# A change to a kernel

A Trainium2 kernel in Tile. Each change is traced through the code before it is run; then its result is given, and at the end why.

## The inputs

From the reference program:

~~~python
D_MODEL = 1024
BATCH = 1
SEQ = 512
DEPTH = 1
D_MIX = 2 * D_MODEL
N_GROUPS_MIX = 4
GROUP_W = D_MIX // N_GROUPS_MIX
HEAD_DIM = 64
Q_BLOCK = 128
EPS = 1e-6
NEG_INF = -1e30
TINY = 1e-30
FOX_HEADS = GROUP_W // HEAD_DIM
FOX_F_BIAS_INIT = 2.0
SSM_HEADS = GROUP_W // HEAD_DIM
SSM_STATE = 128
SSM_GROUPS = 2
SSM_CONV = 4
SSM_CHUNK = 128
SSM_CONV_DIM = GROUP_W + 2 * SSM_GROUPS * SSM_STATE
DT_MIN = 1e-3
DT_MAX = 1e-1
NSA_HEADS = GROUP_W // HEAD_DIM
NSA_KV_HEADS = 2
NSA_REP = NSA_HEADS // NSA_KV_HEADS
NSA_KV_W = NSA_KV_HEADS * HEAD_DIM
CMP_BLOCK = 32
CMP_STRIDE = 16
CMP_HIDDEN = 2 * HEAD_DIM
SEL_BLOCK = 64
SEL_TOPK = 16
WINDOW = 512
SEL_FORCE = 1e9
MEM_TOKENS = 256
MEM_HEADS = 4
MEM_HEAD_DIM = GROUP_W // MEM_HEADS
REL_BUCKETS = 32
REL_MAX_DIST = 128
FOX_COLS = 4 * GROUP_W + FOX_HEADS
SSM_COLS = GROUP_W + SSM_CONV_DIM + SSM_HEADS
NSA_COLS = 2 * GROUP_W + 6 * NSA_KV_W + 3 * NSA_HEADS
MEM_COLS = 2 * GROUP_W
_drawn_inputs = setup_inputs
def setup_inputs(seed: int = 0) -> dict:
    key = jax.random.key(seed)
    ks = jax.random.split(key, 20)
    f32 = jnp.float32
    def nrm(k, shape, scale):
        return scale * jax.random.normal(k, shape, f32)
    dt = jnp.exp(jax.random.uniform(ks[7], (DEPTH, SSM_HEADS), f32, math.log(DT_MIN), math.log(DT_MAX)))
    return {
        'x': nrm(ks[0], (BATCH, SEQ, D_MODEL), 1.0),
        'mem': nrm(ks[1], (BATCH, MEM_TOKENS, D_MODEL), 1.0),
        'norm_g': 1.0 + nrm(ks[2], (DEPTH, D_MODEL), 0.02),
        'w_in': nrm(ks[3], (DEPTH, D_MODEL, IN_COLS), D_MODEL ** -0.5),
        'fox_f_bias': FOX_F_BIAS_INIT + nrm(ks[4], (DEPTH, FOX_HEADS), 0.5),
        'ssm_conv_w': nrm(ks[5], (DEPTH, SSM_CONV, SSM_CONV_DIM), SSM_CONV ** -0.5),
        'ssm_conv_b': nrm(ks[6], (DEPTH, SSM_CONV_DIM), 0.02),
        'ssm_dt_bias': dt + jnp.log(-jnp.expm1(-dt)),
        'ssm_a_log': jnp.log(jax.random.uniform(ks[8], (DEPTH, SSM_HEADS), f32, 1.0, 16.0)),
        'ssm_d': 1.0 + nrm(ks[9], (DEPTH, SSM_HEADS), 0.1),
        'ssm_norm_g': 1.0 + nrm(ks[10], (DEPTH, GROUP_W), 0.02),
        'nsa_cmp_pe': nrm(ks[11], (DEPTH, 2, CMP_BLOCK, HEAD_DIM), 0.02),
        'nsa_cmp_w1': nrm(ks[12], (DEPTH, 2, CMP_BLOCK * HEAD_DIM, CMP_HIDDEN), (CMP_BLOCK * HEAD_DIM) ** -0.5),
        'nsa_cmp_w2': nrm(ks[13], (DEPTH, 2, CMP_HIDDEN, HEAD_DIM), CMP_HIDDEN ** -0.5),
        'rel_bias_table': nrm(ks[14], (REL_BUCKETS, NSA_HEADS), 0.5),
        'mem_norm_g': 1.0 + nrm(ks[15], (DEPTH, D_MODEL), 0.02),
        'w_mem_kv': nrm(ks[16], (DEPTH, D_MODEL, 2 * GROUP_W), D_MODEL ** -0.5),
        'w_out': nrm(ks[17], (DEPTH, D_MIX, D_MODEL), D_MIX ** -0.5),
        'final_norm_g': 1.0 + nrm(ks[18], (D_MODEL,), 0.02),
    }
def setup_inputs(seed=0):
    import zlib
    import numpy as np
    out = dict(_drawn_inputs(seed))
    spreads = {}
    factors = {'norm_g': 4.187,
     'ssm_conv_b': 30.344,
     'ssm_norm_g': 47.416,
     'nsa_cmp_pe': 37.022,
     'rel_bias_table': 3.498,
     'mem_norm_g': 8.0,
     'final_norm_g': 8.477,
     'ssm_d': 8.0}
    for name, (base, spread) in spreads.items():
        noise = np.random.default_rng([zlib.crc32(name.encode()), seed]).standard_normal(out[name].shape)
        drawn = base * np.exp(spread * noise) if base else spread * noise
        out[name] = __import__('jax').numpy.asarray(drawn.astype(out[name].dtype))
    for name, factor in factors.items():
        out[name] = (out[name] * factor).astype(out[name].dtype)
    return out
~~~

## The kernel

This version passes the check below. Parts that the changes do not touch are left out, as marked.

~~~python
import math
from contextlib import ExitStack
import numpy as np
import concourse.bass as bass
import concourse.tile as tile
from concourse import mybir
from concourse._compat import with_exitstack
FT = mybir.dt.float32
FR = mybir.dt.float32r
BF = mybir.dt.bfloat16
AF = mybir.ActivationFunctionType
OP = mybir.AluOpType
S, D, M = 512, 1024, 256
KT = D // 128
BIG = 1e30
EPS = 1e-6
BTW = 528
RVW = 656
WARM = 14
QF, QM, QN, QS = 70e3, 50e3, 130e3, 8e3
FOX, SSM, NSA, MEM = 0, 2056, 3600, 5416
ORDER = (
    [("bv", i) for i in range(4)] + [("bc", i) for i in range(3)]
    + [("fq", 0), ("fk", 0), ("fq", 1), ("fk", 1), ("fg", 0), ("fq", 2), ("fk", 2), ("fg", 1),
       ("fq", 3), ("fk", 3), ("fg", 2), ("fg", 3)]
    + [("mk", i) for i in range(4)] + [("mv", i) for i in range(4)] + [("mq", 0)]
    + [("mq", 1), ("mg", 0), ("mq", 2), ("mg", 1), ("mq", 3), ("mg", 2), ("mg", 3)]
    + [("kc", 0), ("vc", 0), ("ks", 0), ("kw", 0), ("nq", 0)]
    + [("nq", 1), ("ng", 0), ("wo0", 0), ("wo0", 1), ("wo0", 2), ("wo0", 3), ("wo3", 0), ("wo3", 1), ("nq", 2), ("ng", 1), ("wo3", 2), ("wo3", 3), ("nq", 3),
       ("ng", 2), ("ng", 3)]
    + [("xb", i) for i in range(8)]
    + [("z", i) for i in range(4)]
    + [("wo2", i) for i in range(4)]
    + [("wo1", i) for i in range(4)]
)
class Sched:
    def __init__(self, ready):
        self.ready = ready
        self.todo = []
        self.done = set()
        self.clock = 0.0
        self.vec = 0.0
        self.spent = 0.0
    def add(self, key, gen):
        self.todo.append((key, gen))
    def fill(self, force=False):
        if not self.todo or not (force or self.ready(self.todo[0][0])):
            return False
        key, gen = self.todo[0]
# ... lines 50 to 53 left out
        except StopIteration:
            self.todo.pop(0)
            self.done.add(key)
        return True
    def need(self, key):
        while key not in self.done:
            self.fill(True)
    def wait(self, lat):
        t = self.clock + lat
        while self.clock < t:
            if not self.fill():
                self.clock = t
    def ran(self, pe, vec, lat):
        self.clock += pe
        self.vec = max(self.vec, self.clock) + vec
        return self.vec + lat
    def pipeline(self, steps, stages, depth, weight, quota):
        n = len(stages)
        at = [0] * n
        due = {}
        total = sum(weight(x) for x in steps)
        base, seen = self.spent, 0.0
        while at[-1] < len(steps):
            best = None
            for k in range(n - 1, -1, -1):
                i = at[k]
                if i >= len(steps) or (k and i >= at[k - 1]) or (k == 0 and i - at[-1] >= depth):
                    continue
                t = due.get((k, i), 0.0)
                if t <= self.clock:
                    best = (t, k, i)
                    break
                if best is None or t < best[0]:
                    best = (t, k, i)
            t, k, i = best
            if t > self.clock:
                if self.fill():
                    continue
                self.clock = t
            if k == 0:
                while self.spent - base < quota * seen / total and self.fill():
                    pass
                seen += weight(steps[i])
            r = stages[k](steps[i])
            due[k + 1, i] = self.ran(*r)
            at[k] += 1
@with_exitstack
def block_kernel(ctx, tc, I, out, dbg=None):
    nc = tc.nc
    V, A, P, T = nc.vector, nc.scalar, nc.gpsimd, nc.tensor
    NG = 52
    sb = ctx.enter_context(tc.tile_pool(name="sb", bufs=1))
    ps = ctx.enter_context(tc.tile_pool(name="ps", bufs=8, space=bass.MemoryType.PSUM))
    dr = ctx.enter_context(tc.tile_pool(name="dr", bufs=1, space=bass.MemoryType.DRAM))
    ctx.enter_context(tc.manual_schedule())
    def G(name, dt=FT, w=512, p=128):
        return sb.tile([p, w], dt, name=name, tag="g", bufs=NG)
    def B4(name, shape, dt=FT):
        return sb.tile(shape, dt, name=name, tag="b4", bufs=8)
    def C1(name, shape, dt=FT):
        return sb.tile(shape, dt, name=name)
    def SM(name, w):
        return sb.tile([128, w], FT, name=name, tag="sm", bufs=20)
    def MD(name, w):
        return sb.tile([128, w], FT, name=name, tag="md", bufs=6)
    def PS(name):
        return ps.tile([128, 512], FT, name=name, tag="ps", bufs=8)
    raw, wh, wl, state = {}, {}, {}, {"load": 0, "split": 0, "next": 0}
    def load(n):
        while state["load"] < min(n, len(ORDER)):
            i = state["load"]
            raw[i] = sb.tile([128, 1024], FT, name="raw", bufs=2)
            nc.sync.dma_start(out=raw[i], in_=I["wst"][i])
            state["load"] += 1
    def split(n):
        while state["split"] < min(n, len(ORDER)):
            i = state["split"]
            load(i + 1)
            wh[i] = sb.tile([128, 1024], FR, name="wh", bufs=4)
            wl[i] = sb.tile([128, 1024], FR, name="wl", bufs=4)
            A.activation(wh[i], raw[i], AF.Copy)
            P.tensor_tensor(out=wl[i], in0=raw[i], in1=wh[i].bitcast(FT), op=OP.subtract)
            del raw[i]
            state["split"] += 1
    def get(key):
        i = state["next"]
        assert ORDER[i] == key, (ORDER[i], key)
        state["next"] += 1
        split(i + 3)
        load(i + 5)
        return wh.pop(i), wl.pop(i)
    vec = C1("vec", [128, 120])
    nc.sync.dma_start(out=vec, in_=I["vec"])
    xt = [G(f"xt{k}") for k in range(KT)]
    for k in range(KT):
        nc.sync.dma_start(out=xt[k], in_=I["xT"][:, k, :])
        if k in (0, 2):
            load(k // 2 + 1)
    xn = [B4("xn", [128, D]) for t in range(4)]
    for t in range(4):
        nc.sync.dma_start(out=xn[t], in_=I["xn"][t])
    cst = C1("cst", [128, 788])
    nc.sync.dma_start(out=cst, in_=I["cst"])
    ident, U, cmask, ind = cst[:, 0:128], cst[:, 128:256], cst[:, 256:768], cst[:, 768:776]
    m4, cgi = cst[0:64, 776:780], cst[0:64, 780:788]
    v_ng, v_mg = vec[:, 0:8], vec[:, 8:16]
    v_cw, v_cb = vec[:, 16:48], vec[:, 48:56]
    v_d, v_sg = vec[:, 56:60], vec[:, 60:64]
    v_pe = vec[:, 64:96]
    v_fd, v_al = vec[:, 96:112], vec[:, 112:120]
# ... lines 164 to 167 left out
    def rsq(src, n, scale, name):
        v = SM(name + "v", n)
        V.tensor_scalar(out=v, in0=src, scalar1=scale, scalar2=EPS, op0=OP.mult, op1=OP.add)
        r = SM(name + "r", n)
        P.tensor_tensor(out=r, in0=v, in1=nhalf[:, :n], op=OP.pow)
        return r
    def bcast_rows(p, r, n, c0=0):
        for t in range(n):
            T.matmul(p[:, t * 128:(t + 1) * 128], r[:, c0 + t:c0 + t + 1].to_broadcast([128, 128]), ident,
                     start=True, stop=True)
    def three(out_, a, b, first, last, n):
        pairs = ((a[0], b[0]), (a[0], b[1]), (a[1], b[0]))
        for i, (x, y) in enumerate(pairs):
            T.matmul(out_, x, y, start=first and i == 0, stop=last and i == 2)
    warm = G("warm", BF)
    V.memset(warm, 0.0)
    pw = PS("pw")
    for i in range(WARM):
        T.matmul(pw, warm[:, :128], warm, start=True, stop=True)
    fv = [G(f"fv{t}") for t in range(4)]
    nv = C1("nv", [128, 4, 296])
    uh, ul, hh, hl = [], [], [], []
    for k in range(KT):
        uh.append(G("uh", FR))
        A.activation(uh[k], xt[k], AF.Copy, scale=v_ng[:, k:k + 1])
        ul.append(G("ul", FR))
        V.scalar_tensor_tensor(out=ul[k], in0=xt[k], scalar=v_ng[:, k:k + 1], in1=uh[k].bitcast(FT),
                               op0=OP.mult, op1=OP.subtract)
        if k % 2:
            split(min(k // 2 + 1, 2))
    ss = SM("ss", 4)
    for t in range(4):
        A.activation(xn[t], xn[t], AF.Square, accum_out=ss[:, t:t + 1])
    rx = rsq(ss, 4, 1.0 / D, "rx")
    def proj_b(name, n, per, width):
        pb = [PS("pb") for t in range(4)]
        for i in range(n):
            h_, l_ = get((name, i))
            ks_ = range(i * per, min((i + 1) * per, KT))
            for x, w_ in (("h", h_), ("l", l_)):
                for k in ks_:
                    cs = slice((k - i * per) * width, (k - i * per + 1) * width)
                    for t in range(4):
                        tk = slice(t * 128, (t + 1) * 128)
                        if x == "h":
                            T.matmul(pb[t][:, :width], uh[k][:, tk], w_[:, cs], start=k == 0, stop=False)
                            T.matmul(pb[t][:, :width], ul[k][:, tk], w_[:, cs], start=False, stop=False)
                        else:
                            T.matmul(pb[t][:, :width], uh[k][:, tk], w_[:, cs], start=False, stop=k == KT - 1)
            if name == "bc" and i == 0:
                norm_x()
        return pb
    def norm_x():
        pr = PS("pr")
        bcast_rows(pr, rx, 4)
        for k in range(KT):
            V.scalar_tensor_tensor(out=xt[k], in0=xt[k], scalar=v_ng[:, k:k + 1], in1=pr, op0=OP.mult, op1=OP.mult)
            hh.append(G("hh", FR))
            A.activation(hh[k], xt[k], AF.Copy)
            hl.append(G("hl", FR))
            P.tensor_tensor(out=hl[k], in0=xt[k], in1=hh[k].bitcast(FT), op=OP.subtract)
    def scaled(t, out_, in_):
        if t % 2:
            A.activation(out_, in_, AF.Copy, scale=rx[:, t:t + 1])
        else:
            V.tensor_scalar(out=out_, in0=in_, scalar1=rx[:, t:t + 1], scalar2=None, op0=OP.mult)
    pb = proj_b("bv", 4, 2, 512)
    for t in range(4):
        scaled(t, fv[t], pb[t])
    mt = [G("mt") for _ in range(4)]
    for i in range(4):
        nc.sync.dma_start(out=mt[i].rearrange("p (k m) -> p k m", k=2), in_=I["memT"][:, 2 * i:2 * i + 2, :])
    mn = [B4("mn", [128, D]) for _ in range(2)]
    for t in range(2):
        nc.sync.dma_start(out=mn[t], in_=I["mn"][t])
    pb = proj_b("bc", 3, 3, 296)
    for t in range(4):
        scaled(t, nv[:, t, :], pb[t][:, :296])
    o_hl = {}
    def ready(key):
        return not key[0].startswith("wo") or (int(key[0][2]), 3) in o_hl
    bg = Sched(ready)
    R = {}
    def tile_a(key, sink, h=None, width=512):
        h_, l_ = get(key)
        p = PS("pj")
        hi, lo = h if h else (hh, hl)
        for k in range(KT):
            cs = slice(k * 128, (k + 1) * 128)
            three(p[:, :width], (h_[:, cs], l_[:, cs]), (hi[k], lo[k]), k == 0, k == KT - 1, width)
            yield 3 * 0.43 * width
        sink(p[:, :width], key)
    def s_split(scale, width=512):
        def sink(p, key):
            if width == 512:
                hi, lo = G("qh", FR), G("ql", FR)
            else:
                t = G("qh", FR)
                hi, lo = t[:, :width], t[:, width:2 * width]
            if scale == 1.0:
                A.copy(out=hi, in_=p)
                V.tensor_tensor(out=lo, in0=p, in1=hi.bitcast(FT), op=OP.subtract)
            else:
                A.activation(hi, p, AF.Copy, scale=scale)
                V.scalar_tensor_tensor(out=lo, in0=p, scalar=scale, in1=hi.bitcast(FT), op0=OP.mult, op1=OP.subtract)
            R[key] = (hi, lo)
        return sink
    def s_q(p, key):
        L = [G("L", FR) for _ in range(2)]
# ... lines 277 to 284 left out
    def split_k(p, Rs, lo, cs, scale):
        for a in range(2):
            x, y = slice(64 * a, 64 * a + 64), slice(64 - 64 * a, 128 - 64 * a)
            A.activation(Rs[a][x, cs], p[x], AF.Copy, scale=scale)
        for a in range(2):
            x, y = slice(64 * a, 64 * a + 64), slice(64 - 64 * a, 128 - 64 * a)
            V.scalar_tensor_tensor(out=lo[x, cs], in0=p[x], scalar=scale, in1=Rs[a][x, cs].bitcast(FT),
                                   op0=OP.mult, op1=OP.subtract)
            V.tensor_scalar(out=Rs[a][y, cs], in0=p[x], scalar1=scale, scalar2=None, op0=OP.mult)
    def s_k(p, key):
        Rs, lo = [G("Rk", FR) for _ in range(2)], G("Rl", FR)
        split_k(p, Rs, lo, slice(0, 512), 1.0)
        R[key] = (Rs, lo)
    def qk(p, L, Rs, lo, a, qs, cs, start=True):
        hs = slice(64 * a, 64 * a + 64)
        T.matmul(p, L[a][:, qs], Rs[a][:, cs], start=start, stop=False)
        T.matmul(p, L[a][hs, qs], lo[hs, cs], start=False, stop=True)
    def s_gate(p, key):
        g = G("sg")
        A.activation(g, p, AF.Tanh, scale=0.5)
        V.scalar_tensor_tensor(out=g, in0=g, scalar=1.0, in1=p, op0=OP.add, op1=OP.mult)
        R[key] = g
    def put_o(mixer, j, o):
        hi, lo = G("oh", FR), G("ol", FR)
        A.copy(out=hi, in_=o)
        P.tensor_tensor(out=lo, in0=o, in1=hi.bitcast(FT), op=OP.subtract)
        o_hl[mixer, j] = (hi, lo)
    acc = []
    def load_acc():
        for t in range(4):
            acc.append(sb.tile([128, D], FT, name="acc", tag="b4", bufs=8))
            nc.sync.dma_start(out=acc[t], in_=I["xn"][t])
# ... lines 317 to 330 left out
    adders = {
        "fq": lambda k: tile_a(k, s_q),
        "fk": lambda k: tile_a(k, s_k),
        "fg": lambda k: tile_a(k, s_gate),
        "nq": lambda k: tile_a(k, s_q),
        "ng": lambda k: tile_a(k, s_gate),
        "z": lambda k: tile_a(k, s_gate),
        "mq": lambda k: tile_a(k, s_split(-(128 ** -0.5))),
        "mg": lambda k: tile_a(k, s_gate),
        "wo0": lambda k: out_proj(0, k[1]),
        "wo1": lambda k: out_proj(1, k[1]),
        "wo2": lambda k: out_proj(2, k[1]),
        "wo3": lambda k: out_proj(3, k[1]),
    }
    sp = C1("sp", [128, 4, 16])
    dA = C1("dA", [128, 32])
    gat = C1("gat", [128, 4, 24])
    def smalls():
        y = SM("y", 64).rearrange("p (t c) -> p t c", t=4)
        V.tensor_tensor(out=y, in0=nv[:, :, 256:272], in1=v_fd[:, None, :].to_broadcast([128, 4, 16]), op=OP.add)
        V.tensor_scalar(out=y[:, :, 0:8], in0=y[:, :, 0:8], scalar1=-1.0, scalar2=None, op0=OP.mult)
        e = SM("e", 64).rearrange("p (t c) -> p t c", t=4)
        V.scalar_tensor_tensor(out=e, in0=y, scalar=-1.0, in1=y, op0=OP.mult, op1=OP.max)
        A.activation(e, e, AF.Exp, scale=-1.0)
        z = SM("z", 64).rearrange("p (t c) -> p t c", t=4)
        V.tensor_scalar(out=z, in0=e, scalar1=2.0, scalar2=None, op0=OP.add)
        V.reciprocal(z, z)
        V.tensor_tensor(out=z, in0=z, in1=e, op=OP.mult)
        z2 = SM("z2", 64).rearrange("p (t c) -> p t c", t=4)
        V.tensor_tensor(out=z2, in0=z, in1=z, op=OP.mult)
        V.tensor_scalar(out=e, in0=z2, scalar1=1.0 / 17, scalar2=None, op0=OP.mult)
        for n in (15, 13, 11, 9, 7, 5, 3):
            V.scalar_tensor_tensor(out=e, in0=e, scalar=1.0 / n, in1=z2, op0=OP.add, op1=OP.mult)
        V.scalar_tensor_tensor(out=e, in0=e, scalar=1.0, in1=z, op0=OP.add, op1=OP.mult)
        V.tensor_scalar(out=y, in0=y, scalar1=0.0, scalar2=None, op0=OP.max)
        V.scalar_tensor_tensor(out=sp, in0=e, scalar=2.0, in1=y, op0=OP.mult, op1=OP.add)
        for i in range(4):
            V.tensor_copy(out=s4f.rearrange("p (t c) -> p t c", t=4)[:, :, 32 * i:32 * i + 8], in_=sp[:, :, 0:8])
        ea = SM("ea", 8)
        A.activation(ea, v_al, AF.Exp)
        V.scalar_tensor_tensor(out=dA.rearrange("p (t h) -> p t h", t=4), in0=sp[:, :, 8:16], scalar=-1.0,
                               in1=ea[:, None, :].to_broadcast([128, 4, 8]), op0=OP.mult, op1=OP.mult)
        A.activation(gat, nv[:, :, 272:296], AF.Tanh, scale=0.5)
        V.tensor_scalar(out=gat, in0=gat, scalar1=1.0, scalar2=0.5, op0=OP.add, op1=OP.mult)
    s4f = G("s4")
    P.memset(s4f, 0.0)
    def fox_bias():
        s4 = s4f.rearrange("p (t c) -> p t c", t=4)
        p = PS("pd")
        for t in range(4):
            for u in range(t + 1):
                T.matmul(p[:, t * 128:(t + 1) * 128], s4[:, u, :], U if u == t else ones, start=u == 0, stop=u == t)
        cr = G("cr", FR)
        A.activation(cr, p, AF.Copy, scale=-1.0)
        for r in (slice(32, 64), slice(96, 128)):
            V.scalar_tensor_tensor(out=cr[r], in0=p[r], scalar=-1.0, in1=cr[r].bitcast(FT),
                                   op0=OP.mult, op1=OP.subtract)
        sel = B4("sel", [128, 8, 128], FR)
        V.tensor_copy(out=sel, in_=ind[:, :, None].to_broadcast([128, 8, 128]))
        return cr, sel
    def softmax_neg(p, w, mask, nm, sm_, name):
        t = G(name, FT, w) if w > 64 else SM(name, w)
        V.tensor_tensor_reduce(out=t, in0=p, in1=mask, scale=1.0, scalar=BIG / 10, op0=OP.add, op1=OP.min, accum_out=nm)
        A.activation(t, t, AF.Exp, scale=-1.0, bias=nm, accum_out=sm_)
        return t
    evac_turn = [0]
    def evac(out_, in_):
        evac_turn[0] += 1
        if evac_turn[0] % 2:
            A.copy(out=out_, in_=in_)
        else:
            V.tensor_copy(out=out_, in_=in_)
    def transposes(blocks, pts):
# ... lines 404 to 414 left out
    def fox():
        st = {}
        def s1(s):
            j, b = s
            if b == 0:
                bg.need(("fk", j))
            if b >= 2 and j < 3:
                bg.need((("fq", "fk")[b - 2], j + 1))
            L = R["fq", j]
            Rs, lo = R["fk", j]
            w = (b + 1) * 128
            qs = slice(b * 128, (b + 1) * 128)
# ... lines 427 to 436 left out
            for a in range(2):
                V.tensor_scalar(out=pr[a], in0=pr[a], scalar1=rs[:, a:a + 1], scalar2=None, op0=OP.mult)
            st[s] = pr
            return 6 * max(107, 0.42 * w), 4.0 * w + 250, 1.4 * w + 2000
        def s2(s):
            j, b = s
            pr = st[s]
            pts = []
            transposes([pr[a][:, k * 128:(k + 1) * 128] for a in range(2) for k in range(b + 1)], pts)
            st[s] = pts
            return 218 * (b + 1), 300 * (b + 1), 1500
        def s3(s):
            j, b = s
            pts = st.pop(s)
            if b == 0:
                st["o"] = PS("pO")
            o = st["o"]
            for k in range(b + 1):
                for a in range(2):
                    T.matmul(o[64 * a:64 * a + 64, b * 128:(b + 1) * 128],
                             fv[k][:, (2 * j + a) * 64:(2 * j + a + 1) * 64], pts[a * (b + 1) + k],
                             start=k == 0, stop=k == b)
            if b == 3:
                bg.need(("fg", j))
                of = G("of")
                V.scalar_tensor_tensor(out=of, in0=o, scalar=0.5, in1=R.pop(("fg", j)), op0=OP.mult, op1=OP.mult)
                put_o(0, j, of)
                del R["fq", j], R["fk", j]
            return 274 * (b + 1), 0, 0
        bg.pipeline([(j, b) for j in range(4) for b in range(4)], [s1, s2, s3], 4,
                    lambda s: s[1] + 2, QF)
    rv = dr.tile([8, RVW], FT, name="rv")
    rows = [[dr.tile([128, RVW], FT, name=f"rows{j}_{a}") for a in range(2)] for j in range(4)]
    oneh = B4("oneh", [33, RVW])
    nc.sync.dma_start(out=oneh, in_=I["onehot"])
    tb = C1("tb", [33, 8])
    nc.sync.dma_start(out=tb[0:32], in_=I["rel"])
    V.memset(tb[32:33], -BIG)
    w2 = C1("w2", [128, 2, 64])
    nc.sync.dma_start(out=w2, in_=I["w2"])
    w1 = []
    def load_w1():
        for j in range(2):
            w1.append([B4("w1", [128, 8, 128]) for _ in range(2)])
            for h in range(2):
                nc.sync.dma_start(out=w1[j][h], in_=I["w1"][j, :, h * 8:(h + 1) * 8, :])
    def rel_bias():
        sbv = G("rvs", FT, 512), G("rvt", FT, 512)
        for i in range(2):
            p = PS("prv")
            cs = slice(i * 328, (i + 1) * 328)
            T.matmul(p[:8, :328], tb, oneh[:, cs], start=True, stop=True)
            A.activation(sbv[i][:8, :328], p[:8, :328], AF.Copy, scale=-1.0)
            nc.sync.dma_start(out=rv[:, cs], in_=sbv[i][:8, :328])
        for j in range(4):
            for a in range(2):
                src = rv[4 * a + j:4 * a + j + 1, :]
                nc.sync.dma_start(out=rows[j][a], in_=bass.AP(tensor=src.tensor, offset=src.offset,
                                                              ap=[[0, 128], [1, RVW]]))
            yield 0
    def bias_tile(j):
        t = B4("bt", [128, 2, BTW])
        for a in range(2):
            src = rows[j][a]
            nc.sync.dma_start(out=t[:, a, :], in_=bass.AP(tensor=src.tensor, offset=src.offset + 127,
                                                          ap=[[RVW - 1, 128], [1, BTW]]))
        return t
    kcx = [C1("kx0", [128, 544], FR), C1("kx1", [128, 544], FR)], C1("kxl", [128, 544], FR)
    vcm = C1("vcm", [32, 128])
    def s_ks(p, key):
        split_k(p, kcx[0], kcx[1], slice(32, 544), 1.0)
    xst = {}
    def s_kv(p, key):
        t = G("kv")
        A.copy(out=t, in_=p)
        x = B4("xst", [128, 2, 512])
        V.tensor_copy(out=x[0:64, 0, :], in_=t[0:64])
        V.tensor_copy(out=x[64:128, 1, 0:511], in_=t[64:128, 1:512])
        nc.sync.dma_start(out=x[64:128, 0, 0:511], in_=t[0:64, 1:512])
        nc.sync.dma_start(out=x[0:64, 1, :], in_=t[64:128, :])
        xst[key[0]] = x
    def compress():
        bg.need(("kc", 0))
        bg.need(("vc", 0))
        for x in (kcx[0][0], kcx[0][1], kcx[1]):
            V.memset(x[:, 0:32].bitcast(FT), 0.0)
        V.memset(vcm, 0.0)
        xp, ps_ = [], []
        for j, nm in ((0, "kc"), (1, "vc")):
            x = xst.pop(nm)
            xp.append(B4("xp", [128, 16, 62]))
            for c2 in range(2):
                for g in range(2):
                    P.tensor_tensor(
                        out=xp[j][:, c2 * 8:(c2 + 1) * 8, g * 31:(g + 1) * 31],
                        in0=bass.AP(tensor=x.tensor, offset=x.offset + g * 512 + c2 * 16,
                                    ap=[x.ap[0], [2, 8], [16, 31]]),
                        in1=v_pe[:, j * 16 + c2 * 8:j * 16 + c2 * 8 + 8, None].to_broadcast([128, 8, 31]), op=OP.add)
        bg.wait(5000)
        for j in range(2):
            p = PS("pcm")
            for i in range(16):
                T.matmul(p[:, :62], w1[j][i // 8][:, i % 8, :], xp[j][:, i, :], start=i == 0, stop=i == 15)
            th = SM("th", 62)
            A.activation(th, p[:, :62], AF.Tanh, scale=0.5)
            V.scalar_tensor_tensor(out=th, in0=th, scalar=1.0, in1=p[:, :62], op0=OP.add, op1=OP.mult)
            ps_.append(th)
        bg.wait(1000)
        q = PS("pcq")
        for g in range(2):
            T.matmul(q[64 * g:64 * g + 64, :31], w2[:, 0, :], ps_[0][:, g * 31:(g + 1) * 31], start=True, stop=True)
        split_k(q[:, :31], kcx[0], kcx[1], slice(0, 31), 0.5)
        q = PS("pcq")
        for g in range(2):
            T.matmul(q[:31, g * 64:(g + 1) * 64], ps_[1][:, g * 31:(g + 1) * 31], w2[:, 1, :], start=True, stop=True)
        A.activation(vcm[0:31], q[:31, :128], AF.Copy, scale=0.5)
    def nsa():
        st, bts = {}, {}
        def s1(s):
# ... lines 556 to 567 left out
            L = R["nq", j]
# ... lines 569 to 593 left out
            pcp = SM("pcp", 32)
            V.memset(pcp, 0.0) if nc_ < 32 else None
            V.tensor_scalar(out=pcp[:, :nc_], in0=tc_, scalar1=rs[:, 0:1], scalar2=None, op0=OP.mult)
            V.tensor_scalar(out=ts, in0=ts, scalar1=rs[:, 1:2], scalar2=None, op0=OP.mult)
            V.tensor_scalar(out=tw, in0=tw, scalar1=rs[:, 2:3], scalar2=None, op0=OP.mult)
            st[s] = (pcp, ts, tw)
            return 4 * max(107, 0.42 * w) + (214 if b == 3 else 30), 4.0 * w + 700, 1.4 * w + 2500
        def s2(s):
            j, b, a = s
            pcp, ts, tw = st[s]
            pts = []
            blocks = [t[:, k * 128:(k + 1) * 128] for t in (ts, tw) for k in range(b + 1)]
# ... lines 606 to 609 left out
            evac(ct[:32], p[:32, :128])
            st[s] = (pts, ct)
            return 218 * (b + 1) + 109, 300 * (b + 1), 2000
        def s3(s):
            j, b, a = s
            if a == 0:
                return 0, 0, 0
            if b == 0:
                st["o"] = PS("pO")
            o = st["o"]
            pa = [st.pop((j, b, x)) for x in range(2)]
            os_ = [o[64 * x:64 * x + 64, b * 128:(b + 1) * 128] for x in range(2)]
            for x in range(2):
                T.matmul(os_[x], vcm[:, x * 64:(x + 1) * 64], pa[x][1][:32], start=True, stop=False)
            for br in range(2):
                for k in range(b + 1):
                    for x in range(2):
                        T.matmul(os_[x], nv[:, k, br * 128 + x * 64:br * 128 + x * 64 + 64], pa[x][0][br * (b + 1) + k],
                                 start=False, stop=br == 1 and k == b)
            if b == 3:
                bg.need(("ng", j))
                of = G("of")
                V.scalar_tensor_tensor(out=of, in0=o, scalar=0.5, in1=R.pop(("ng", j)), op0=OP.mult, op1=OP.mult)
                put_o(2, j, of)
                del R["nq", j]
            return 548 * (b + 1) + 274, 0, 0
        bg.pipeline([(j, b, a) for j in range(4) for b in range(4) for a in range(2)], [s1, s2, s3], 4,
                    lambda s: s[1] + 2, QN)
    xs = {}
    def s_conv(p, key):
        i = key[1]
        cb = sb.tile([128, 516], FT, name="cb", bufs=2)
        y = G("xs")
        V.memset(cb[:, 0:3], 0.0)
        A.copy(out=cb[:, 3:515], in_=p)
        A.activation(y, p, AF.Identity, scale=cwh[:, i * 4 + 3:i * 4 + 4], bias=cbh[:, i:i + 1])
        for k in range(3):
            V.scalar_tensor_tensor(out=y, in0=cb[:, k:k + 512], scalar=cwh[:, i * 4 + k:i * 4 + k + 1], in1=y,
                                   op0=OP.mult, op1=OP.add)
        th = G("th")
        A.activation(th, y, AF.Tanh)
        V.scalar_tensor_tensor(out=y, in0=th, scalar=1.0, in1=y, op0=OP.add, op1=OP.mult)
        xs[i] = y
    cwh = C1("cwh", [128, 32])
    V.tensor_scalar(out=cwh, in0=v_cw, scalar1=0.5, scalar2=None, op0=OP.mult)
    cbh = C1("cbh", [128, 8])
    V.tensor_scalar(out=cbh, in0=v_cb, scalar1=0.5, scalar2=None, op0=OP.mult)
    umask = C1("umask", [128, 128])
    V.tensor_scalar(out=umask, in0=U, scalar1=BIG, scalar2=-BIG, op0=OP.mult, op1=OP.add)
    def ssm_pre():
        pa = PS("pa")
        T.matmul(pa[:, 0:32], U, dA, start=True, stop=True)
        T.matmul(pa[:, 32:64], ones, dA, start=True, stop=True)
        nacs, dte, decR = (C1(n, [128, 32]) for n in ("nacs", "dte", "decR"))
        V.tensor_scalar(out=nacs, in0=pa[:, 0:32], scalar1=-1.0, scalar2=None, op0=OP.mult)
        V.tensor_tensor(out=dte, in0=pa[:, 32:64], in1=nacs, op=OP.add)
        A.activation(dte, dte, AF.Exp)
        A.activation(decR, pa[:, 32:64], AF.Exp)
        dA2 = SM("dA2", 64)
        V.tensor_copy(out=dA2[:, 0:32], in_=dA)
        V.tensor_copy(out=dA2[:, 32:64], in_=dA)
        pa = PS("pa")
        T.matmul(pa[:64, :128], dA2, U, start=True, stop=True)
        ar = sb.tile([64, 128], FR, name="ar", tag="md", bufs=6)
        A.copy(out=ar, in_=pa[:64, :128])
        V.tensor_tensor(out=ar[32:64], in0=pa[32:64, :128], in1=ar[32:64].bitcast(FT), op=OP.subtract)
        bd = G("bd", FR)
        V.tensor_tensor(out=bd[:64].rearrange("p (i l) -> p i l", i=4),
                        in0=ar.bitcast(FT)[:, None, :].to_broadcast([64, 4, 128]),
                        in1=m4[:, :, None].to_broadcast([64, 4, 128]), op=OP.mult)
        cgs = B4("cgs", [64, 8, 128], FR)
        V.tensor_copy(out=cgs, in_=cgi[:, :, None].to_broadcast([64, 8, 128]))
        return nacs, dte, decR, bd, cgs
    def ssm():
        for i in range(8):
            bg.need(("xb", i))
        def hb(t, c):
            return t[:, c * 8:(c + 1) * 8, None].to_broadcast([128, 8, 64])
        dtv = SM("dtv", 32)
        V.tensor_copy(out=dtv.rearrange("p (t h) -> p t h", t=4), in_=sp[:, :, 8:16])
        y = [G("ys") for _ in range(4)]
        prev = None
        st = {}
        def s1(c):
            ck = slice(c * 128, (c + 1) * 128)
            prs = []
            for g in range(2):
                pr = PS("pR")
# ... lines 698 to 710 left out
            for g in range(2):
                pr = prs[g]
                m = G("m")
                V.tensor_tensor(out=m.rearrange("p (h l) -> p h l", h=4), in0=pr.rearrange("p (h l) -> p h l", h=4),
                                in1=umask[:, None, :].to_broadcast([128, 4, 128]), op=OP.add)
                mt.append(m)
                if c:
# ... lines 718 to 730 left out
            for g in range(2):
                m = mt[g]
                for i in range(4):
                    h = c * 8 + g * 4 + i
                    A.activation(m[:, i * 128:(i + 1) * 128], m[:, i * 128:(i + 1) * 128], AF.Exp, bias=nacs[:, h:h + 1])
                mv = m.rearrange("p (h l) -> p h l", h=4)
                V.tensor_tensor(out=mv, in0=mv, in1=pg[:, None, g * 128:(g + 1) * 128].to_broadcast([128, 4, 128]),
                                op=OP.mult)
                if c:
                    ev = ce[g].rearrange("p (h l) -> p h l", h=4)
                    P.tensor_tensor(out=ev, in0=ev, in1=xs[6 + g][:, None, ck].to_broadcast([128, 4, 128]), op=OP.mult)
            st[c] = (xdt, mt, ce, bt, xde)
            return 1800, 3200, 2500
        def s2(c):
            nonlocal prev
            xdt, mt, ce, bt, xde = st[c]
            old = prev
            if c < 3:
                pst = PS("pst")
                for g in range(2):
                    T.matmul(pst[:, g * 256:(g + 1) * 256], bt[:, g * 128:(g + 1) * 128], xde[:, g * 256:(g + 1) * 256],
                             start=True, stop=True)
                new = G("prev")
                if c == 0:
                    V.tensor_copy(out=new, in_=pst)
                else:
                    nvw = new.rearrange("p (h d) -> p h d", h=8)
                    V.tensor_tensor(out=nvw, in0=prev.rearrange("p (h d) -> p h d", h=8), in1=hb(decR, c), op=OP.mult)
                    V.tensor_tensor(out=new, in0=new, in1=pst, op=OP.add)
                prev = new
            st[c] = (xdt, mt, ce, old)
            return 860, 0, 0
        def s3(c):
            ck = slice(c * 128, (c + 1) * 128)
            xdt, mt, ce, old = st.pop(c)
            po = PS("pY")
            for j in range(4):
                for a in range(2):
                    h = 2 * j + a
                    T.matmul(po[64 * a:64 * a + 64, j * 128:(j + 1) * 128], xdt[:, h * 64:(h + 1) * 64],
                             mt[j // 2][:, (h % 4) * 128:(h % 4 + 1) * 128], start=True, stop=c == 0)
                if c:
                    for a in range(2):
                        h = 2 * j + a
                        T.matmul(po[64 * a:64 * a + 64, j * 128:(j + 1) * 128], old[:, h * 64:(h + 1) * 64],
                                 ce[j // 2][:, (h % 4) * 128:(h % 4 + 1) * 128], start=False, stop=True)
            for j in range(4):
                V.scalar_tensor_tensor(out=y[j][:, ck], in0=xs[j][:, ck], scalar=v_d[:, j:j + 1],
                                       in1=po[:, j * 128:(j + 1) * 128], op0=OP.mult, op1=OP.add)
            return 2200, 900, 0
        bg.pipeline(list(range(4)), [s1, s2, s3], 2, lambda s: 1, QS)
        sqs = []
        for j in range(4):
            bg.need(("z", j))
            V.scalar_tensor_tensor(out=y[j], in0=y[j], scalar=0.5, in1=R.pop(("z", j)), op0=OP.mult, op1=OP.mult)
            sqs.append(G("sq"))
            A.activation(sqs[j], y[j], AF.Square)
            if j % 2:
                P.tensor_tensor(out=sqs[j], in0=sqs[j], in1=sqs[j - 1], op=OP.add)
        bg.wait(5000)
        pn = PS("pn")
        for g in range(2):
# ... lines 793 to 796 left out
        r = rsq(pn[:, 0:8], 8, 1.0 / 256, "rs")
        bg.wait(1800)
        for g in range(2):
            pr = PS("prs")
# ... lines 801 to 806 left out
    def mem_r():
        ms = SM("ms", 2)
        for t in range(2):
            A.activation(mn[t], mn[t], AF.Square, accum_out=ms[:, t:t + 1])
        return rsq(ms, 2, 1.0 / D, "rm")
    def prep_mem(r):
        pr = PS("prm")
        bcast_rows(pr, r, 2)
        for i in range(4):
            hi, lo = G("mh", FR), G("ml", FR)
            for k in range(2):
                cs = slice(k * 256, (k + 1) * 256)
                V.scalar_tensor_tensor(out=mt[i][:, cs], in0=mt[i][:, cs], scalar=v_mg[:, 2 * i + k:2 * i + k + 1],
                                       in1=pr[:, :256], op0=OP.mult, op1=OP.mult)
            A.copy(out=hi, in_=mt[i])
            P.tensor_tensor(out=lo, in0=mt[i], in1=hi.bitcast(FT), op=OP.subtract)
            for k in range(2):
                mh.append(hi[:, k * 256:(k + 1) * 256])
                ml.append(lo[:, k * 256:(k + 1) * 256])
            yield 0
    def mem_v():
        p = [PS("pmv") for _ in range(2)]
        mvt = [G("mv") for _ in range(2)]
        for i in range(4):
            h_, l_ = get(("mv", i))
            for k2 in range(2):
                k = 2 * i + k2
                cs = slice(k2 * 512, (k2 + 1) * 512)
                for t in range(2):
                    tk = slice(t * 128, (t + 1) * 128)
                    three(p[t], (mh[k][:, tk], ml[k][:, tk]), (h_[:, cs], l_[:, cs]), k == 0, k == 7, 512)
                    yield 648
        for t in range(2):
            evac(mvt[t], p[t])
        R["mv"] = mvt
    def mem():
        st = {}
        def s1(s):
            j, b2 = s
            bg.need(("mq", min(j + b2, 3)))
            qh, ql = R["mq", j]
            kh, kl = R["mk", j]
            p = PS("pS")
            for i in range(2):
                qs = slice((2 * b2 + i) * 128, (2 * b2 + i + 1) * 128)
                three(p[:, i * 256:(i + 1) * 256], (qh[:, qs], ql[:, qs]), (kh, kl), True, True, 0)
            nm, sm_, rs = SM("nm", 2), SM("sm", 2), SM("rs", 2)
            V.tensor_reduce(out=nm, in_=p.rearrange("p (i m) -> p i m", i=2), axis=mybir.AxisListType.X, op=OP.min)
            t = G("pM")
            for i in range(2):
                cs = slice(i * 256, (i + 1) * 256)
                A.activation(t[:, cs], p[:, cs], AF.Exp, scale=-1.0, bias=nm[:, i:i + 1], accum_out=sm_[:, i:i + 1])
            V.reciprocal(rs, sm_)
            for i in range(2):
                cs = slice(i * 256, (i + 1) * 256)
                V.tensor_scalar(out=t[:, cs], in0=t[:, cs], scalar1=rs[:, i:i + 1], scalar2=None, op0=OP.mult)
            st[s] = t
            return 660, 1400, 3000
        def s2(s):
            t = st[s]
            p = PS("pT")
            for k in range(2):
                for i in range(2):
                    T.transpose(p[:, (k * 2 + i) * 128:(k * 2 + i + 1) * 128],
                                t[:, i * 256 + k * 128:i * 256 + (k + 1) * 128], ident)
            pt = G("pt")
            evac(pt, p)
            st[s] = pt
            return 440, 300, 1500
        def s3(s):
            j, b2 = s
            pt = st.pop(s)
            if b2 == 0:
                st["o"] = PS("pO")
            o = st["o"]
            for k in range(2):
                T.matmul(o[:, b2 * 256:(b2 + 1) * 256], R["mv"][k][:, j * 128:(j + 1) * 128],
                         pt[:, k * 256:(k + 1) * 256], start=k == 0, stop=k == 1)
            if b2 == 1:
                bg.need(("mg", j))
                of = G("of")
                V.scalar_tensor_tensor(out=of, in0=o, scalar=0.5, in1=R.pop(("mg", j)), op0=OP.mult, op1=OP.mult)
                put_o(3, j, of)
                del R["mq", j], R["mk", j]
            return 860, 0, 0
        bg.pipeline([(j, b) for j in range(4) for b in range(2)], [s1, s2, s3], 3, lambda s: 1, QM)
    smalls()
    rm = mem_r()
    extra = {
        "kc": lambda k: tile_a(k, s_kv), "vc": lambda k: tile_a(k, s_kv),
        "ks": lambda k: tile_a(k, s_ks), "kw": lambda k: tile_a(k, s_k),
        "xb": lambda k: tile_a(k, s_conv),
        "mk": lambda k: tile_a(k, s_split(1.0, 256), (mh, ml), 256),
    }
    adders.update(extra)
    seen_mv = False
    for key in ORDER[7:]:
        if key[0] == "mv":
            if not seen_mv:
                bg.add(("mv", 0), mem_v())
                seen_mv = True
            continue
        if key == ("fg", 2):
            bg.add(("memx", 0), prep_mem(rm))
        if key == ("mk", 0):
            bg.add(("rel", 0), rel_bias())
        bg.add(key, adders[key[0]](key))
    bg.need(("fq", 0))
    cr, sel = fox_bias()
    bg.need(("fk", 0))
    fox()
    load_w1()
    mem()
    compress()
    nacs, dte, decR, bd, cgs = ssm_pre()
    nsa()
    ssm()
    while bg.todo:
        bg.fill(True)
    fg_ = B4("fgn", [128, D])
    nc.sync.dma_start(out=fg_, in_=I["fng"])
    for t in range(4):
        sq = sb.tile([128, 1024], FT, name="raw", bufs=2)
        ss = SM("ss", 1)
        A.activation(sq, acc[t], AF.Square, accum_out=ss)
        r = rsq(ss, 1, 1.0 / D, "rf")
        V.scalar_tensor_tensor(out=acc[t], in0=acc[t], scalar=r, in1=fg_, op0=OP.mult, op1=OP.mult)
        nc.sync.dma_start(out=out[t], in_=acc[t])
def _bucket(dist):
    n = max(dist, 0)
    if n < 16:
        return n
    return min(16 + int(math.log(n / 16) / math.log(8) * 16), 31)
def _layout(a):
    c = np.ascontiguousarray
# ... lines 942 to 946 left out
    def ta(m, cols):
        return m[:, cols].reshape(8, 128, 128).transpose(1, 0, 2).reshape(128, 1024)
    def r(b, j):
        return np.arange(b + 128 * j, b + 128 * (j + 1))
    bcols = np.concatenate([np.arange(NSA + 896, NSA + 1024), np.arange(NSA + 1152, NSA + 1280),
                            np.arange(FOX + 2048, FOX + 2056), np.arange(SSM + 1536, SSM + 1544),
                            np.arange(NSA + 1280, NSA + 1304)])
    bv = w[:, FOX + 1024:FOX + 1536].reshape(8, 128, 512)
    bc = np.concatenate([w[:, bcols].reshape(8, 128, 296), np.zeros((1, 128, 296), w.dtype)])
    mv = wm[:, 512:].reshape(8, 128, 512)
    rows = {0: np.arange(512), 1: np.arange(512, 1024), 2: 1024 + nperm, 3: np.arange(1536, 2048)}
    wst = np.zeros((len(ORDER), 128, 1024), w.dtype)
    for i, (k, j) in enumerate(ORDER):
        if k == "bv":
            wst[i] = bv[2 * j:2 * j + 2].transpose(1, 0, 2).reshape(128, 1024)
        elif k == "bc":
            wst[i, :, :888] = bc[3 * j:3 * j + 3].transpose(1, 0, 2).reshape(128, 888)
        elif k == "mv":
            wst[i] = mv[2 * j:2 * j + 2].transpose(1, 0, 2).reshape(128, 1024)
        elif k == "mk":
            wst[i] = ta(wm, r(0, j))
        elif k[:2] == "wo":
            m = wo[rows[int(k[2])]].reshape(4, 128, 1024)[:, :, 256 * j:256 * (j + 1)]
            wst[i] = m.transpose(1, 0, 2).reshape(128, 1024)
        else:
            cols = {"fq": lambda: r(FOX, j), "fk": lambda: r(FOX + 512, j), "fg": lambda: r(FOX + 1536, j),
                    "z": lambda: r(SSM, j), "xb": lambda: r(SSM + 512, j),
# ... lines 974 to 979 left out
    def cols(v, n):
        return np.asarray(v).reshape(n, 128).T
    def rep(v):
        return np.broadcast_to(np.asarray(v).reshape(1, -1), (128, np.asarray(v).size))
# ... lines 984 to 1014 left out
def build(nc, arrays, dbg=None):
    I = {n: nc.dram_tensor("in_" + n, v.shape, mybir.dt.from_np(v.dtype), kind="ExternalInput").ap()
         for n, v in arrays.items()}
    out = nc.dram_tensor("out_0", (4, 128, 1024), FT, kind="ExternalOutput").ap()
    with tile.TileContext(nc) as tc:
        block_kernel(tc, I, out, dbg)
def kernel(**inputs):
    import concourse.bacc as bacc
    from concourse.bass_utils import run_bass_kernel_spmd
    arrays = _layout(inputs)
    nc = bacc.Bacc("TRN2", target_bir_lowering=False, num_devices=1)
    build(nc, arrays)
    r = run_bass_kernel_spmd(nc, [{"in_" + n: v for n, v in arrays.items()}], core_ids=[0])
    return r.results[0]["out_0"].reshape(1, 512, 1024)
~~~

## The check

Each version is built for the chip and then run in the instruction-level simulator with its race detector on. The run must end, and the outputs must be finite and agree with the reference within bounds. A version can fail by a data race, a semaphore race, a deadlock, NaN or inf, wrong values, a read of memory that it has not written, or a refusal by the build. The simulator fills memory that was never written with NaN and refuses most reads of bytes that still belong to an earlier tile. Tile gives a tile its slot at its first write; tiles of one tag take their slots in the order in which the code first writes them, while other ready work may be reordered; a deadlock over slots is found when the kernel is built.

## Change 1, to the kernel above

~~~diff
--- before.py
+++ after.py
@@ -21,14 +21,14 @@
 FOX, SSM, NSA, MEM = 0, 2056, 3600, 5416
 ORDER = (
     [("bv", i) for i in range(4)] + [("bc", i) for i in range(3)]
-    + [("fq", 0), ("fk", 0), ("fq", 1), ("fk", 1), ("fg", 0), ("fq", 2), ("fk", 2), ("fg", 1),
-       ("fq", 3), ("fk", 3), ("fg", 2), ("fg", 3)]
-    + [("mk", i) for i in range(4)] + [("mv", i) for i in range(4)] + [("mq", 0)]
+    + [("fq", 0), ("fk", 0), ("fq", 1), ("mk", 0), ("fk", 1), ("fg", 0), ("mk", 1), ("fq", 2), ("fk", 2), ("fg", 1),
+       ("mk", 2), ("fq", 3), ("fk", 3), ("mk", 3), ("fg", 2), ("fg", 3)]
+    + [("mv", i) for i in range(4)] + [("mq", 0)]
     + [("mq", 1), ("mg", 0), ("mq", 2), ("mg", 1), ("mq", 3), ("mg", 2), ("mg", 3)]
     + [("kc", 0), ("vc", 0), ("ks", 0), ("kw", 0), ("nq", 0)]
-    + [("nq", 1), ("ng", 0), ("wo0", 0), ("wo0", 1), ("wo0", 2), ("wo0", 3), ("wo3", 0), ("wo3", 1), ("nq", 2), ("ng", 1), ("wo3", 2), ("wo3", 3), ("nq", 3),
-       ("ng", 2), ("ng", 3)]
-    + [("xb", i) for i in range(8)]
+    + [("nq", 1), ("ng", 0), ("wo0", 0), ("wo0", 1), ("wo0", 2), ("wo0", 3), ("wo3", 0), ("wo3", 1), ("nq", 2),
+       ("ng", 1), ("wo3", 2), ("wo3", 3), ("nq", 3), ("ng", 2)]
+    + [("xb", i) for i in range(8)] + [("ng", 3)]
     + [("z", i) for i in range(4)]
     + [("wo2", i) for i in range(4)]
     + [("wo1", i) for i in range(4)]
@@ -101,7 +101,7 @@
 def block_kernel(ctx, tc, I, out, dbg=None):
     nc = tc.nc
     V, A, P, T = nc.vector, nc.scalar, nc.gpsimd, nc.tensor
-    NG = 52
+    NG = 50
     sb = ctx.enter_context(tc.tile_pool(name="sb", bufs=1))
     ps = ctx.enter_context(tc.tile_pool(name="ps", bufs=8, space=bass.MemoryType.PSUM))
     dr = ctx.enter_context(tc.tile_pool(name="dr", bufs=1, space=bass.MemoryType.DRAM))
@@ -122,7 +122,7 @@
     def load(n):
         while state["load"] < min(n, len(ORDER)):
             i = state["load"]
-            raw[i] = sb.tile([128, 1024], FT, name="raw", bufs=2)
+            raw[i] = sb.tile([128, 1024], FT, name="raw", bufs=3)
             nc.sync.dma_start(out=raw[i], in_=I["wst"][i])
             state["load"] += 1
     def split(n):
@@ -147,8 +147,8 @@
     xt = [G(f"xt{k}") for k in range(KT)]
     for k in range(KT):
         nc.sync.dma_start(out=xt[k], in_=I["xT"][:, k, :])
-        if k in (0, 2):
-            load(k // 2 + 1)
+        if k in (0, 2, 5):
+            load({0: 1, 2: 2, 5: 3}[k])
     xn = [B4("xn", [128, D]) for t in range(4)]
     for t in range(4):
         nc.sync.dma_start(out=xn[t], in_=I["xn"][t])
@@ -184,6 +184,8 @@
     pw = PS("pw")
     for i in range(WARM):
         T.matmul(pw, warm[:, :128], warm, start=True, stop=True)
+    s4f = G("s4")
+    P.memset(s4f, 0.0)
     fv = [G(f"fv{t}") for t in range(4)]
     nv = C1("nv", [128, 4, 296])
     uh, ul, hh, hl = [], [], [], []
@@ -214,7 +216,7 @@
                             T.matmul(pb[t][:, :width], ul[k][:, tk], w_[:, cs], start=False, stop=False)
                         else:
                             T.matmul(pb[t][:, :width], uh[k][:, tk], w_[:, cs], start=False, stop=k == KT - 1)
-            if name == "bc" and i == 0:
+            if name == "bv" and i == 2:
                 norm_x()
         return pb
     def norm_x():
@@ -225,7 +227,7 @@
             hh.append(G("hh", FR))
             A.activation(hh[k], xt[k], AF.Copy)
             hl.append(G("hl", FR))
-            P.tensor_tensor(out=hl[k], in0=xt[k], in1=hh[k].bitcast(FT), op=OP.subtract)
+            (P if k % 2 else V).tensor_tensor(out=hl[k], in0=xt[k], in1=hh[k].bitcast(FT), op=OP.subtract)
     def scaled(t, out_, in_):
         if t % 2:
             A.activation(out_, in_, AF.Copy, scale=rx[:, t:t + 1])
@@ -372,8 +374,6 @@
                                in1=ea[:, None, :].to_broadcast([128, 4, 8]), op0=OP.mult, op1=OP.mult)
         A.activation(gat, nv[:, :, 272:296], AF.Tanh, scale=0.5)
         V.tensor_scalar(out=gat, in0=gat, scalar1=1.0, scalar2=0.5, op0=OP.add, op1=OP.mult)
-    s4f = G("s4")
-    P.memset(s4f, 0.0)
     def fox_bias():
         s4 = s4f.rearrange("p (t c) -> p t c", t=4)
         p = PS("pd")
@@ -456,14 +456,19 @@
                     T.matmul(o[64 * a:64 * a + 64, b * 128:(b + 1) * 128],
                              fv[k][:, (2 * j + a) * 64:(2 * j + a + 1) * 64], pts[a * (b + 1) + k],
                              start=k == 0, stop=k == b)
+            st["e", s] = o
+            return 274 * (b + 1), 0, 600
+        def s4(s):
+            j, b = s
+            o = st.pop(("e", s))
             if b == 3:
                 bg.need(("fg", j))
                 of = G("of")
                 V.scalar_tensor_tensor(out=of, in0=o, scalar=0.5, in1=R.pop(("fg", j)), op0=OP.mult, op1=OP.mult)
                 put_o(0, j, of)
                 del R["fq", j], R["fk", j]
-            return 274 * (b + 1), 0, 0
-        bg.pipeline([(j, b) for j in range(4) for b in range(4)], [s1, s2, s3], 4,
+            return 0, 0, 0
+        bg.pipeline([(j, b) for j in range(4) for b in range(4)], [s1, s2, s3, s4], 5,
                     lambda s: s[1] + 2, QF)
     rv = dr.tile([8, RVW], FT, name="rv")
     rows = [[dr.tile([128, RVW], FT, name=f"rows{j}_{a}") for a in range(2)] for j in range(4)]
@@ -626,14 +631,21 @@
                     for x in range(2):
                         T.matmul(os_[x], nv[:, k, br * 128 + x * 64:br * 128 + x * 64 + 64], pa[x][0][br * (b + 1) + k],
                                  start=False, stop=br == 1 and k == b)
+            st["e", s] = o
+            return 548 * (b + 1) + 274, 0, 600
+        def s4(s):
+            j, b, a = s
+            if a == 0:
+                return 0, 0, 0
+            o = st.pop(("e", s))
             if b == 3:
                 bg.need(("ng", j))
                 of = G("of")
                 V.scalar_tensor_tensor(out=of, in0=o, scalar=0.5, in1=R.pop(("ng", j)), op0=OP.mult, op1=OP.mult)
                 put_o(2, j, of)
                 del R["nq", j]
-            return 548 * (b + 1) + 274, 0, 0
-        bg.pipeline([(j, b, a) for j in range(4) for b in range(4) for a in range(2)], [s1, s2, s3], 4,
+            return 0, 0, 0
+        bg.pipeline([(j, b, a) for j in range(4) for b in range(4) for a in range(2)], [s1, s2, s3, s4], 5,
                     lambda s: s[1] + 2, QN)
     xs = {}
     def s_conv(p, key):
@@ -668,6 +680,7 @@
         dA2 = SM("dA2", 64)
         V.tensor_copy(out=dA2[:, 0:32], in_=dA)
         V.tensor_copy(out=dA2[:, 32:64], in_=dA)
+        bg.wait(1000)
         pa = PS("pa")
         T.matmul(pa[:64, :128], dA2, U, start=True, stop=True)
         ar = sb.tile([64, 128], FR, name="ar", tag="md", bufs=6)
@@ -681,8 +694,7 @@
         V.tensor_copy(out=cgs, in_=cgi[:, :, None].to_broadcast([64, 8, 128]))
         return nacs, dte, decR, bd, cgs
     def ssm():
-        for i in range(8):
-            bg.need(("xb", i))
+        bg.need(("z", 3))
         def hb(t, c):
             return t[:, c * 8:(c + 1) * 8, None].to_broadcast([128, 8, 64])
         dtv = SM("dtv", 32)
@@ -759,7 +771,7 @@
                     V.tensor_tensor(out=new, in0=new, in1=pst, op=OP.add)
                 prev = new
             st[c] = (xdt, mt, ce, old)
-            return 860, 0, 0
+            return 860, 1200, 1500
         def s3(c):
             ck = slice(c * 128, (c + 1) * 128)
             xdt, mt, ce, old = st.pop(c)
@@ -882,14 +894,19 @@
             for k in range(2):
                 T.matmul(o[:, b2 * 256:(b2 + 1) * 256], R["mv"][k][:, j * 128:(j + 1) * 128],
                          pt[:, k * 256:(k + 1) * 256], start=k == 0, stop=k == 1)
+            st["e", s] = o
+            return 860, 0, 600
+        def s4(s):
+            j, b2 = s
+            o = st.pop(("e", s))
             if b2 == 1:
                 bg.need(("mg", j))
                 of = G("of")
                 V.scalar_tensor_tensor(out=of, in0=o, scalar=0.5, in1=R.pop(("mg", j)), op0=OP.mult, op1=OP.mult)
                 put_o(3, j, of)
                 del R["mq", j], R["mk", j]
-            return 860, 0, 0
-        bg.pipeline([(j, b) for j in range(4) for b in range(2)], [s1, s2, s3], 3, lambda s: 1, QM)
+            return 0, 0, 0
+        bg.pipeline([(j, b) for j in range(4) for b in range(2)], [s1, s2, s3, s4], 4, lambda s: 1, QM)
     smalls()
     rm = mem_r()
     extra = {
@@ -906,9 +923,9 @@
                 bg.add(("mv", 0), mem_v())
                 seen_mv = True
             continue
-        if key == ("fg", 2):
+        if key == ("fq", 1):
             bg.add(("memx", 0), prep_mem(rm))
-        if key == ("mk", 0):
+        if key == ("mv", 0):
             bg.add(("rel", 0), rel_bias())
         bg.add(key, adders[key[0]](key))
     bg.need(("fq", 0))
@@ -919,6 +936,7 @@
     mem()
     compress()
     nacs, dte, decR, bd, cgs = ssm_pre()
+    bg.need(("nq", 1))
     nsa()
     ssm()
     while bg.todo:
@@ -926,7 +944,7 @@
     fg_ = B4("fgn", [128, D])
     nc.sync.dma_start(out=fg_, in_=I["fng"])
     for t in range(4):
-        sq = sb.tile([128, 1024], FT, name="raw", bufs=2)
+        sq = sb.tile([128, 1024], FT, name="raw", bufs=3)
         ss = SM("ss", 1)
         A.activation(sq, acc[t], AF.Square, accum_out=ss)
         r = rsq(ss, 1, 1.0 / D, "rf")
~~~

### Trace

1. The diff, hunk by hunk.
- ORDER: `mk` items spread among the fox items, `("ng", 3)` after the `xb` items. `_layout` packs by iterating ORDER.
- `NG` 52 to 50; `raw` bufs 2 to 3; a third early `load`.
- `s4f` and its memset move before `fv` (tag "g").
- `norm_x()` fires after `bv` i == 2 instead of `bc` i == 0.
- `hl` subtraction alternates between P and V.
- fox, nsa and mem get a stage `s4`; depths become 5, 5 and 4. PSUM tile `pO` is held in `st["e", s]`.
- `ssm_pre` gains `bg.wait(1000)`; `ssm` needs `("z", 3)`; s2's return numbers change.
- `prep_mem` is added at `("fq", 1)`, `rel_bias` at `("mv", 0)`.
- `bg.need(("nq", 1))` before `nsa()`; the final `sq` uses raw bufs=3.

2. Space. A "g" slot is 512 × 4 = 2048 bytes per partition, so two fewer free 4096. One more raw buffer is 1024 × 4 = 4096. The net is zero.

3. Weight ring. `get` at i runs `split(i + 3)` and `load(i + 5)`, so raw tiles i+3 and i+4 are loaded but unsplit: two, with three slots. The first trips load 0, 1 and 2 during the xt loop; `split` covers 0 and 1, and 2 waits. `wh` holds i, i+1 and i+2, three of four. The raw ring closes.

4. `norm_x` earlier. It reads `rx`, `ident`, `xt` and `v_ng`. `rx = rsq(ss, 4, ...)` precedes the first `proj_b`. It overwrites `xt[k]`, whose earlier readers (`uh`, `ul`) were issued before. PSUM holds four `pb` and one `pr`, below eight. It fires once, since `bv` has i = 0..3. The even-k subtraction on V has two SBUF inputs both starting at partition 0 and an SBUF output. The Trainium skill's VectorE page warns only of inputs in different start quadrants, so that hazard does not arise.

5. `s4f`. The P memset covers the tile; `smalls` later copies columns into it with V and `fox_bias` reads it. The write still precedes both.

6. The stage `s4`. In fox, s3 at (0, 0) makes `pO` and stores it under ("e", (0, 0)); s4 pops that key. At b = 3, s4 does the gate and deletes `R["fq", j]`, which only s1 of the same j reads. If s3 of (1, 0) runs before s4 of (0, 3), `st["o"]` is replaced, but the "e" key keeps the old tile. In nsa, a == 0 returns from both s3 and s4 and no key is missing. In mem, b2 == 1 does the gate. At most two `pO`, plus one generator's tiles and one stage's tiles, use PSUM in the printed lines.

7. Does NG = 50 suffice in fox? By hand near (2, 3): `hh`/`hl` 16, `fv` 4, `mh`/`ml` 8, `cr` 1, q/k for j = 2 and 3 ten, `oh`/`ol` 4, `mk0..2` 3, which is 46. Steps in flight add about five: two for (2, 3), two for (2, 2), one `pts` of (2, 1). That is 51 in code order. The last `pts` is read by PE matmuls of s3 that do not depend on the V write waiting for a slot, so PE can release it. This is tight, not a proven deadlock; `transposes` and part of fox are left out, so the exact count stays open.

8. The background queue. Does every generator still enter it? The loop after the edit runs over ORDER[7:], whose first trips are ("fq", 0) and ("fk", 0), added plainly. The third trip is ("fq", 1): `bg.add(("memx", 0), prep_mem(rm))` precedes it, so `mh` and `ml` fill before `("mk", 0)`, which comes next. That half is right.

9. Now the trip with key ("mv", 0). The loop begins:
`if key[0] == "mv":`
`if not seen_mv:` then `bg.add(("mv", 0), mem_v())` and `seen_mv = True`, then `continue`.
The `continue` leaves the body for every key whose first element is "mv". Further down stands the changed test `if key == ("mv", 0):` with `bg.add(("rel", 0), rel_bias())`. A key that reaches this line cannot have first element "mv". The test is false on all trips: ("fq", 1) false, ("mk", 3) false, ("mq", 0) false, and ("mv", 0..3) never arrive. The earlier trigger, ("mk", 0), did not take the `continue`. So `rel_bias()` is never called from any printed line.

10. What depended on it? `rel_bias` writes `rv` by `nc.sync.dma_start(out=rv[:, cs], ...)` and fills `rows[j][a]` by `nc.sync.dma_start(out=rows[j][a], ...)`. No other printed line writes either. `bias_tile(j)` reads `src = rows[j][a]` into `t[:, a, :]`, a [128, 528] pattern starting at offset 127 with row step 655. These DRAM tiles have had no first write, and their bytes are unwritten.
The call of `bias_tile` is not printed. Its only printed use is its definition, and `bts = {}` in nsa points to the left-out part of s1 (lines 556 to 567). The output needs the relative bias, so the call almost certainly stands there.

11. Could a wait turn this into something else? A hidden `bg.need(("rel", 0))` could never be met: `need` repeats `fill(True)` until the key is done, and no generator is queued under that key. No printed line asks for that key; `need` calls shown name fk, fq, fg, kc, vc, mq, mg, ng, nq, xb or z. In the old order every pop up to `("kc", 0)` forced rel through because `todo` is served in order, so no explicit need was required.

12. Remaining places, briefly. `bg.need(("z", 3))` covers all `xb`, which precede `z`. `("ng", 3)` after `xb` is reached by s4's need with only queue-order work ahead. `wo2` stays gated by `ready` until `(2, 3)` is in `o_hl`. `bg.wait(1000)` only fills background work. The `sq` tile shares the raw tag with matching bufs.

13. Weighing. The certain fault is that `rel_bias` is queued behind an unreachable test, so the bias rows are read with no writer on every schedule. The slot margin in step 7 is only a possibility. An unwritten read should be met first, as a refused read of unwritten DRAM bytes; NaN in the nsa scores is the same fault seen later, and a failure in `need` would take an unseen need of `("rel", 0)`. The forecast is a read of memory never written.

Verdict before the run: it reads memory that it has not written, or goes out of bounds (chance of passing: 4 in 100).

### Result

The version produced NaN or inf.

~~~text
NonfiniteError: rows0_0_489 has 67584 nan elements, 100%
~~~

## Trying a fix

Steps 9 and 10 found this fault. The message's `rows0_0` is `rows[0][0]`, and 67584 is 128 × 528, the pattern read by `bias_tile(0)`; all of it is NaN. A reachable trigger must queue `rel_bias()` before nsa. The other moved trigger, `("fq", 1)`, is reachable.

~~~diff
--- before.py
+++ after.py
@@ -926,5 +926,5 @@
         if key == ("fq", 1):
             bg.add(("memx", 0), prep_mem(rm))
-        if key == ("mv", 0):
+        if key == ("mq", 0):
             bg.add(("rel", 0), rel_bias())
         bg.add(key, adders[key[0]](key))
~~~

The key `("mq", 0)` follows the four mv items and does not take the `continue`, so `rel_bias()` is queued once, and mem's need of `("mq", 0)` runs it before nsa. It adds two transient "g" tiles and one PSUM tile at a point where fox's emitted steps free `fv` and the q/k tiles, which suits NG = 50. Wrong values or a slot deadlock that the NaN hid remain possible, but the weight order is unchanged. A pass is likely. Chance of passing: 88 in 100.

The patched version passed the check.

The pass confirms that queueing `rel_bias` cures the NaN; neither the slot margin nor any other hunk was tested alone, and no chip ran it. The patch gives up only a place: the rows are queued behind `mem_v`. The forecast's "one PSUM tile" is false: `p = PS("prv")` runs twice, once per `i`. That fox's steps have by then freed tiles is likely, not assured, since `fill` may run ahead. Nor could the NaN have hidden a slot deadlock of change 1: such a deadlock is found at the build, and change 1 was built and run; only what the patch adds could have brought one.

## Why change 1 failed

By the loop's code, a trigger placed below a `continue` fires only for keys that pass it. Before the change the trigger was `("mk", 0)`, which does. By the check's text, memory that was never written holds NaN, so rows without a writer fail on any schedule.

A chip would be harmed too (not run): by the code nothing stores the rows, so `bias_tile` would load whatever bytes DRAM held.

The trace in hindsight. The forecast of "a refused read of unwritten DRAM bytes" was wrong: the read was reported as NaN in the rows themselves, while step 13 had looked for NaN only later, in the nsa scores. Step 9 decided it.

Step 4 is false in "warns only of inputs in different start quadrants": that VectorE page also warns that the DRAIN does not make a same-engine read-after-write safe. For even k, V writes `xt[k]` and then reads it; Tile generates the semaphores for that. Step 11 lists "xb" among the needs, yet the change removed `bg.need(("xb", i))`. Step 12's "only fills background work" is too strong: `wait` also sets `self.clock = t` when `fill` returns False.

Step 7's 51 rested on left-out lines; the patched version was built and passed with `NG = 50`, so no slot deadlock came. Step 10 guessed the `bias_tile` call; the message's element count bears it out.

To carry over. When a queueing trigger in a loop is moved to a new key, check that this key can reach the test past every earlier `continue`, and ask whether the queued generator is the only writer of buffers read later.
